# A change to a kernel

A Trainium2 kernel in Tile for eight cores. Each change is traced through the code before it is run; then its result is given, and at the end why.

## The inputs

From the reference program:

~~~python
D_MODEL = 1024
BATCH = 1
SEQ = 256
DEPTH = 2
EPS = 1e-6
Q_BLOCK = 128
RET_HEADS = 4
RET_DK = 128
RET_DV = 256
RET_CHUNK = 128
DIFF_HEADS = 8
DIFF_DH = 64
MLA_HEADS = 16
MLA_Q_LORA = 256
MLA_KV_LORA = 128
MLA_NOPE = 64
MLA_ROPE = 32
MLA_V = 64
ROPE_THETA = 10000.0
REL_BUCKETS = 32
REL_MAX_DIST = 128
D_FF = 4 * D_MODEL
N_BRANCH = 3
RET_QK_W = RET_HEADS * RET_DK
RET_V_W = RET_HEADS * RET_DV
DIFF_QK_W = 2 * DIFF_HEADS * DIFF_DH
DIFF_V_W = DIFF_HEADS * 2 * DIFF_DH
MLA_QH = MLA_NOPE + MLA_ROPE
MLA_KVH = MLA_NOPE + MLA_V
MLA_V_W = MLA_HEADS * MLA_V
IN_SPLITS = (RET_QK_W, RET_QK_W, RET_V_W, RET_V_W,
             DIFF_QK_W, DIFF_QK_W, DIFF_V_W,
             MLA_Q_LORA, MLA_KV_LORA, MLA_ROPE,
             N_BRANCH * D_MODEL)
D_IN = sum(IN_SPLITS)
kernel_name = 'hybrid_gated_retention_diffattn_mla_block'
_drawn_inputs = setup_float32
def setup_float32(seed: int = 0) -> dict:
    key = jax.random.key(0)
    ks = jax.random.split(key, 32)
    f32 = jnp.float32
    def w(k, shape, fan_in):
        return jax.random.normal(k, shape, f32) * fan_in ** -0.5
    def gain(k, shape):
        return 1.0 + 0.05 * jax.random.normal(k, shape, f32)
    L = DEPTH
    return {
        'x': jax.random.normal(ks[0], (BATCH, SEQ, D_MODEL), f32),
        'rel_bias': 0.5 * jax.random.normal(ks[1], (REL_BUCKETS, DIFF_HEADS), f32),
        'pre_mix_g': gain(ks[2], (L, D_MODEL)),
        'w_in': w(ks[3], (L, D_MODEL, D_IN), D_MODEL),
        'w_ret_o': w(ks[4], (L, RET_V_W, D_MODEL), RET_V_W),
        'lambda_q1': 0.1 * jax.random.normal(ks[5], (L, DIFF_DH), f32),
        'lambda_k1': 0.1 * jax.random.normal(ks[6], (L, DIFF_DH), f32),
        'lambda_q2': 0.1 * jax.random.normal(ks[7], (L, DIFF_DH), f32),
        'lambda_k2': 0.1 * jax.random.normal(ks[8], (L, DIFF_DH), f32),
        'diff_subln_g': gain(ks[9], (L, 2 * DIFF_DH)),
        'w_diff_o': w(ks[10], (L, DIFF_V_W, D_MODEL), DIFF_V_W),
        'mla_q_norm_g': gain(ks[11], (L, MLA_Q_LORA)),
        'w_mla_uq': w(ks[12], (L, MLA_Q_LORA, MLA_HEADS * MLA_QH), MLA_Q_LORA),
        'mla_kv_norm_g': gain(ks[13], (L, MLA_KV_LORA)),
        'w_mla_ukv': w(ks[14], (L, MLA_KV_LORA, MLA_HEADS * MLA_KVH), MLA_KV_LORA),
        'w_mla_o': w(ks[15], (L, MLA_V_W, D_MODEL), MLA_V_W),
        'w_out': w(ks[16], (L, D_MODEL, D_MODEL), D_MODEL),
        'post_mix_g': gain(ks[17], (L, D_MODEL)),
        'pre_mlp_g': gain(ks[18], (L, D_MODEL)),
        'w_up': w(ks[19], (L, D_MODEL, D_FF), D_MODEL),
        'w_down': w(ks[20], (L, D_FF, D_MODEL), D_FF),
        'post_mlp_g': gain(ks[21], (L, D_MODEL)),
    }
def setup_float32(seed=0):
    import zlib
    import numpy as np
    out = dict(_drawn_inputs(seed))
    spreads = {}
    factors = {'mla_q_norm_g': 5.84, 'mla_kv_norm_g': 3.135}
    for name, (base, spread) in spreads.items():
        noise = np.random.default_rng([zlib.crc32(name.encode()), seed]).standard_normal(out[name].shape)
        drawn = base * np.exp(spread * noise) if base else spread * noise
        out[name] = __import__('jax').numpy.asarray(drawn.astype(out[name].dtype))
    for name, factor in factors.items():
        out[name] = (out[name] * factor).astype(out[name].dtype)
    return out
def setup_inputs():
    return {k: jnp.asarray(v).astype(jnp.bfloat16) for k, v in setup_float32(0).items()}
~~~

## The kernel

This version passes the check below. Parts that the changes do not touch are left out, as marked.

~~~python
import math
import ml_dtypes
import numpy as np
import concourse.bass as bass
from concourse import mybir
BF = mybir.dt.bfloat16
F32 = mybir.dt.float32
F16 = mybir.dt.float16
FR = mybir.dt.float32r
AF = mybir.ActivationFunctionType
OP = mybir.AluOpType
GROUPS = [list(range(8))]
EPS = 1e-6
NEG = -1e30
C8 = ("core_a", "core_b", "hbm")
OFF_RQ, OFF_RK, OFF_RV, OFF_RG = 0, 512, 1024, 2048
OFF_DQ, OFF_DK, OFF_DV = 3072, 4096, 5120
OFF_LAT, OFF_GATE = 6144, 6560
def input_shard_spec():
    return {
        "w_ret_o": (None, None, C8),
        "w_diff_o": (None, None, C8),
        "w_mla_o": (None, None, C8),
        "w_out": (None, C8, None),
        "w_up": (None, None, C8),
        "w_down": (None, C8, None),
        "w_mla_uq": (None, None, C8),
        "w_mla_ukv": (None, None, C8),
    }
def _consts():
# ... lines 31 to 74 left out
    for r in range(8):
        cols = np.concatenate([np.arange(16 * r, 16 * r + 16), 128 + np.arange(16 * r, 16 * r + 16)])
        kt[r, :, 0:32] = np.tile(mt[0:32], (2, 1))[:, cols]
        kt[r, :, 32:64] = np.tile(mt[32:64], (2, 1))[:, cols]
    return bf.astype(ml_dtypes.bfloat16), fc.astype(np.float16), mt.astype(f), dt.astype(np.float16), kt
LOG = []
class Sched:
    HOP = {"same": 0.12, "cross": 0.22}
    def __init__(self, banks):
        self.free = {}
        self.chains = []
        self.ev = {}
        self.banks = [[0.0, i] for i in range(banks)]
        self.dma = 0.0
        self.filler = None
    def add(self, prio, gen, t0=0.0):
        self.chains.append(dict(prio=prio, gen=gen, ready=t0, pend=t0, eng=None, cur=None, waiting=None))
# ... lines 92 to 109 left out
    def shared(self, kw, eng):
        return max((t + 0.15 for b in kw.get("rd", kw.get("free", ())) for e, t in b.acc.items() if e != eng), default=0.0)
# ... lines 112 to 160 left out
            eng, dur, fn = c["pick"]
            kw = c["cur"][4]
            if eng == "PE" and self.filler is not None:
                self.filler(self.free.get(eng, 0.0), st)
            self.free[eng] = st + dur
            LOG.append((round(st,2), round(st+dur,2), eng, c["prio"], getattr(c["gen"],"__name__","?"), round(c["ready"],2)))
            for b in kw.get("alloc", ()):
                self.banks.sort()
                b.i = self.banks.pop(0)[1]
            fn()
            end = st + dur
            for b in kw.get("rd", kw.get("free", ())):
                b.acc[eng] = end
            for b in kw.get("free", ()):
                self.banks.append([end, b.i])
            if kw.get("side"):
                c["pend"] = max(c["pend"], end)
            else:
                c["ready"] = end
                c["pend"] = max(c["pend"], end)
                c["eng"] = eng
            if "post" in kw:
                kw["post"](end)
            if not self.advance(c):
                live.remove(c)
        return max(self.free.values())
PRIO = {
    "pre": [4.58, 3.61, 5.2, 0.63],
    "lat": [0.06, 2.18, -0.28, -0.07],
    "vals": [4.31, -0.21, 1.65, 5.05],
    "diff_in": [5.06, 2.25, -0.36, -0.6],
    "diff": [-0.62, 4.81, -0.19, 0.85],
    "mla": [4.33, 3.56, 0.4, 0.93],
    "ret": [0.4, 4.82, 1.56, 3.4],
    "gates": [4.08, 5.17, 3.29, 3.44],
    "wo": [4.21, 2.5, 4.44, 3.05],
    "outp": [0.23, 1.46, 4.99, 0.22],
    "post_mix": [0.38, 0.69, 4.56, 4.58],
    "mlp": [-0.21, 0.4, 4.61, -0.81],
    "down": [0.13, 2.0, 5.25, 4.71],
}
ORDER = [["lat", "s1", "dq", "ml", "dk", "s5", "s2", "rv", "s6", "rt", "s3", "dv", "rqk", "rg", "gg", "out", "o", "s4", "up", "down"],
         ["lat", "dq", "rg", "ml", "gg", "rqk", "dk", "dv", "o", "rv", "out", "up", "down"]]
class Bk:
    i = None
    def __init__(self):
        self.acc = {}
def kernel(tc, ins, outs):
    nc = tc.nc
    out = outs[0]
    pid = nc.sync.partition_id()
    pidv = nc.vector.partition_id()
    pida = nc.scalar.partition_id()
    nc.scalar.preload_act_table_set("natural_log_exp_and_others")
    bf_np, fc_np, mt_np, dt_np, kt_np = _consts()
    d_bf = nc.inline_tensor(bf_np, name="k_bf")
    d_fc = nc.inline_tensor(fc_np, name="k_fc")
    d_mt = nc.inline_tensor(mt_np, name="k_mt")
    d_dt = nc.inline_tensor(dt_np, name="k_dt")
    d_kt = nc.inline_tensor(kt_np, name="k_kt")
    scratch = nc.dram_tensor("bias_scratch", [128, 384], BF)
    from contextlib import ExitStack
    es = ExitStack()
    es_c = ExitStack()
    with es:
        es.enter_context(es_c)
        cp = es.enter_context(tc.sbuf_pool(name="cp", bufs=1))
        ps = es.enter_context(tc.psum_pool(name="ps", bufs=1))
        cache = {}
        def T(name, shape, dtype=F32):
            if name not in cache:
                cache[name] = cp.tile(list(shape), dtype, name=name)
            return cache[name]
        NB = 7
        BANK = [ps.tile([128, 512], F32, name=f"bank{i}") for i in range(8)]
        SC = Sched(NB)
        def pv(b, shape=(128, 512), dtype=F32):
            a = BANK[b.i][:]
            if dtype != F32:
                a = a.bitcast(dtype)
            n = 1
            for s in shape[1:]:
                n *= s
            a = a[0:shape[0], 0:n]
            if len(shape) == 3:
                a = a.rearrange("p (a b) -> p a b", b=shape[2])
            elif len(shape) == 4:
                a = a.rearrange("p (a b c) -> p a b c", b=shape[2], c=shape[3])
            return a
        def PE(n, cols, fn, **kw):
            return ("op", "PE", n * max(0.026, cols * 0.000514), fn, kw)
        def AC(cols, fn, extra=0.0, **kw):
            return ("op", "ACT", 0.1 + cols / 1200 + extra, fn, kw)
        def DV(cols, fn, rate=1, **kw):
            return ("op", "DVE", 0.07 + cols / (960 * rate), fn, kw)
        def CP(o, i, cols, scale=None, **kw):
            if scale is None:
                alt = lambda: nc.vector.tensor_copy(o(), i())
            else:
                alt = lambda: nc.vector.tensor_scalar(out=o(), in0=i(), scalar1=scale, scalar2=None, op0=OP.mult)
            kw["alt"] = [("DVE", 0.07 + cols / 960, alt)]
            return ("op", "ACT", 0.1 + cols / 1200, lambda: act(o(), i(), AF.Copy, **({} if scale is None else dict(scale=scale))), kw)
        def PO(dur, fn, **kw):
            return ("op", "POOL", dur, fn, kw)
        def act(o, i, f, **kw):
            return nc.scalar.activation(out=o, in_=i, func=f, **kw)
        tt = nc.vector.tensor_tensor
        ts = nc.vector.tensor_scalar
        stt = nc.vector.scalar_tensor_tensor
        mm = nc.tensor.matmul
        cpv = nc.vector.tensor_copy
        RV = [{}, {}]
        FIN = [None, None]
        sem_of, box = {}, {}
        def open_block(l):
            es_c.close()
            new = []
            def buf(ll, key, shape, dtype, shared=True):
                nm = "_".join(str(k) for k in key)
                RV[ll][key] = T(f"rv_{nm}" + ("" if shared else f"_{ll}"), shape, dtype)
                new.append((ll, key))
            for t in range(2):
                if l == 1:
                    buf(0, ("e4", t), [128, 1024], BF, False)
                buf(l, ("h", t), [128, 8, 128], BF)
                buf(l, ("lat", t), [128, 8, 64], FR)
                for b in range(3):
                    buf(l, ("e1", b, t), [128, 8, 128], BF)
# ... lines 289 to 293 left out
        def open_final():
            es_c.close()
            for t in range(2):
                FIN[t] = T(f"rv_e1_0_{t}", [128, 8, 128], BF)
            start_block([("fin", t) for t in range(2)], "sf")
        def start_block(new, stream):
            aps = [dst(k) for k in new]
            box["cc"] = es_c.enter_context(tc.collective(replica_groups=GROUPS, shared_outs=aps, sems=len(new), stream=stream))
            for k, r in zip(new, box["cc"].sems):
                sem_of[k] = r
        def dst(key):
            return FIN[key[1]][:].rearrange("p a b -> p (a b)") if key[0] == "fin" else RV[key[0]][key[1]][:]
        def SEND(key, src, pat="R p f -> S p R f", kind="repeat"):
            def fn():
                cc, d, r = box["cc"], dst(key), sem_of[key]
                inc = cc.remote_dma_broadcast_einops(d, src(), remote_sem=r, **{kind: pat}, **(dict(sizes={"m": 16}) if "(m j)" in pat else {}))
                cc.wait_inc(r, inc, acquire=[d])
            def post(end):
                st = slot(end + 0.45, 0.73)
                SC.ev["rv", key] = (st + 0.73 + 0.25, "x")
            return PO(0.15, fn, side=True, post=post)
        queued = []
        def slot(at, us):
            st = max([at] + [q[0] + q[1] for q in queued[-8:] if q[3] <= at] + [b + u for b, u in sent[-4:]])
            sent.append((st, us))
            for q in queued[-8:]:
                if q[3] > at:
                    q[0] += us
                    if q[2] in SC.ev:
                        SC.ev[q[2]] = (SC.ev[q[2]][0] + us, "x")
            SC.dma = max(SC.dma, st) + us
            return st
        sent = []
        loads, ends, every = [], [], []
        def ld(o, i, us, depth=3):
            def fn():
                with nc.allow_non_contiguous_dma(reason="one column of a small table"):
                    d = nc.sync.dma_start(out=o(), in_=i())
                if depth > 7:
                    return
                if len(loads) >= depth:
                    tc.add_manual_dep(d.ins, loads[-depth].ins.name,
                                      mybir.DependencyInfo(mybir.DependencyClass.Sync, mybir.DependencyReason.DATA),
                                      reason="few loads in flight")
                loads.append(d)
            return us, fn
        def LD(ev, o, i, us, depth=3):
            us, fn = ld(o, i, us, depth)
            def post(end):
                st = max(end + 0.65, SC.dma)
                SC.dma = st + us
                queued.append([st, us, ev, end + 0.65])
                every.append(st + us + 0.9)
                if depth < 8:
                    ends.append(st + us + 0.9)
                SC.ev[ev] = (st + us + 1.0, "x")
                SC.free["SP"] = max(end, ends[-depth] if depth < 8 and len(ends) >= depth else 0.0, every[-8] if len(every) > 7 else 0.0)
            return ("op", "SP", 0.46 if us < 1.2 else 0.72, fn, dict(side=True, post=post))
        W = [{}, {}]
        def loader(l):
            w = W[l]
            A = ins["w_in"][l].rearrange("(kt p) n -> p kt n", p=128)
            depth = 3 if l else 4
            def halves(key, o, i, us):
                n = o().shape[1] // 2
                for k in range(2):
                    yield LD((key, l) if k else (key, l, "half"), lambda: o()[:, k * n:k * n + n], lambda: i()[:, k * n:k * n + n],
                             us / 2, depth)
            def cols(key, o, off, n=128, mul=None):
                yield from halves(key, o, lambda: A[:, :, bass.ds((pid * 128 if mul is None else mul) + off, n)], 1.456)
            def after(key):
                return ("wait", ("done", key, 0)) if l else ("join",)
            w["lat"] = T("wlat", [128, 8, 416], BF)
            w["dqk"] = T("wdqk", [128, 2, 8, 128], BF)
            w["v"] = T("wv", [128, 8, 384], BF)
            w["rqk"] = T("wrqk", [128, 2, 8, 128], BF)
            w["g"] = T("wg", [128, 4, 8, 128], BF)
            seg = {}
            def segment(f):
                seg[f.__name__] = f
            @segment
            def lat():
                yield after("lat")
                for i in range(2):
                    yield LD(("lat", i, l), lambda: w["lat"][:, i * 4:i * 4 + 4], lambda: A[:, i * 4:i * 4 + 4, OFF_LAT:OFF_GATE], 1.29)
            @segment
            def dq():
                yield after("dqk")
                yield from cols("dq", lambda: w["dqk"][:, 0], OFF_DQ)
            @segment
            def dk():
                yield after("dqk")
                yield from cols("dk", lambda: w["dqk"][:, 1], OFF_DK)
            @segment
            def s1():
                if l == 0:
                    yield from small
            @segment
            def s2():
                if l == 0:
                    yield ("wait", "brow")
                    yield LD("scratch", lambda: scratch[:, :], lambda: brow[:, 0:384], 0.28, 8)
            @segment
            def s3():
                if l == 0:
                    sv = scratch[:, :].flatten()[127:127 + 128 * 383].rearrange("(q l) -> q l", l=383)[:, 0:256]
                    yield ("wait", "scratch")
                    yield LD("bias", lambda: B[:], lambda: sv, 0.18, 8)
            @segment
            def s4():
                if l == 0:
                    yield from small2[:3]
            @segment
            def s5():
                if l == 0:
                    yield from small2[3:]
            @segment
            def s6():
                if l == 0:
                    yield LD("mt", lambda: mt[64:128, :], lambda: d_mt[:, :], 0.2, 8)
            @segment
            def dv():
                yield after("v")
                yield from cols("dv", lambda: w["v"][:, :, 0:128], OFF_DV)
            @segment
            def rv():
                yield after("v")
                yield from cols("rv", lambda: w["v"][:, :, 128:384], OFF_RV, 256, (pid // 2) * 256)
            @segment
            def ml():
                w["uq"] = T(f"wuq{l}", [128, 2, 192], BF)
                yield LD(("uq", l), lambda: w["uq"][:], lambda: ins["w_mla_uq"][l].rearrange("(kt p) n -> p kt n", p=128), 0.55, 8)
                w["ukv"] = T(f"wukv{l}", [128, 256], BF)
                yield LD(("ukv", l), lambda: w["ukv"][:], lambda: ins["w_mla_ukv"][l], 0.2, 8)
            @segment
            def rqk():
                yield after("rqk")
                yield from cols("rq", lambda: w["rqk"][:, 0], OFF_RQ, 128, (pid // 2) * 128)
                yield from cols("rk", lambda: w["rqk"][:, 1], OFF_RK, 128, (pid // 2) * 128)
            @segment
            def rt():
                if l == 0:
                    yield LD("fc", lambda: fc[:], lambda: d_fc[:, :], 0.38, 8)
                    yield LD("dmask", lambda: dmask[:], lambda: d_dt[bass.ds(pid // 2, 1)].rearrange("a p q -> (a p) q"), 0.28, 8)
            @segment
            def rg():
                yield after("g")
                yield from cols("rg", lambda: w["g"][:, 0], OFF_RG)
            @segment
            def gg():
                yield after("g")
                for b in range(3):
                    yield from cols(f"g{b}", lambda: w["g"][:, 1 + b], OFF_GATE + 1024 * b)
            @segment
            def o():
                yield after("o")
                w["o"] = T("wo", [128, 3, 8, 128], BF)
                for b, nm in enumerate(("w_diff_o", "w_ret_o", "w_mla_o")):
                    yield from halves(f"o{b}", lambda: w["o"][:, b], lambda: ins[nm][l].rearrange("(p kt) n -> p kt n", p=128), 0.76)
            @segment
            def out():
                yield after("out")
                w["out"] = T("wout", [128, 1024], BF)
                yield LD(("out", l), lambda: w["out"][:], lambda: ins["w_out"][l], 0.76)
            @segment
            def up():
                w["up"] = T(f"wup{l}", [128, 8, 512], BF)
                up = ins["w_up"][l].rearrange("(kt p) n -> p kt n", p=128)
                for i in range(4):
                    yield LD(("up", i, l), lambda: w["up"][:, i * 2:i * 2 + 2], lambda: up[:, i * 2:i * 2 + 2], 0.8, depth)
            @segment
            def down():
                w["down"] = T(f"wdown{l}", [128, 4, 1024], BF)
                dn = ins["w_down"][l].rearrange("(kt p) n -> p kt n", p=128)
                for i in range(4):
                    yield LD(("down", i, l), lambda: w["down"][:, i:i + 1], lambda: dn[:, i:i + 1], 0.8, depth)
            for nm in ORDER[l]:
                yield from seg[nm]()
            if l:
                yield ("wait", ("done", "lat", 1, 0), ("done", "lat", 1, 1))
                yield LD("gt", lambda: w["lat"][:].rearrange("p a b -> p (a b)")[:, 0:1024],
                         lambda: ins["post_mlp_g"][1:2, :].to_broadcast([128, 1024]), 0.76, 8)
            yield ("set", ("loads", l))
        xrow = T("xrow", [32, 1024], BF)
        x0 = ins["x"][0]
        for t in range(2):
            nc.sync.dma_start(out=xrow[t * 16:t * 16 + 16, :], in_=x0[bass.ds(pid * 16 + 128 * t, 16), :])
        cb = T("cb", [128, 1024], BF)
        nc.scalar.dma_start(out=cb[:], in_=d_bf[:, :])
        gv = [T("gv0", [16, 128], BF), T("gv1", [48, 128], BF), T("gv2", [8, 128], BF)]
        def gl(i, row, n, nm):
            return gv[i][row:row + n, :], ins[nm][:, :].flatten().rearrange("(r c) -> r c", c=128)
        nc.scalar.dma_start(out=gv[0][:], in_=gl(0, 0, 16, "pre_mix_g")[1])
        small = [LD("s0", lambda: gl(2, 2, 4, "mla_q_norm_g")[0], lambda: gl(2, 2, 4, "mla_q_norm_g")[1], 0.05, 8),
                 LD("s1", lambda: gl(2, 6, 2, "mla_kv_norm_g")[0], lambda: gl(2, 6, 2, "mla_kv_norm_g")[1], 0.05, 8),
                 LD("s2", lambda: gl(2, 0, 2, "diff_subln_g")[0], lambda: gl(2, 0, 2, "diff_subln_g")[1], 0.05, 8)]
        small2 = [LD(f"t{i}", lambda i=i, nm=nm: gl(1, 16 * i, 16, nm)[0], lambda i=i, nm=nm: gl(1, 16 * i, 16, nm)[1], 0.05, 8)
                  for i, nm in enumerate(("post_mix_g", "pre_mlp_g", "post_mlp_g"))]
        ident = cb[:, 0:128]
        ones = cb[:, 128:256]
        sel = cb[:, 256:272]
        prot = cb[:, 272:400]
        ohot = cb[0:33, 432:815]
        fc = T("fc", [128, 512], F16)
        mt = T("mt", [128, 256])
        dmask = T("dmask", [128, 384], F16)
        ktab = T("ktab", [128, 64])
        lamv = T("lamv", [8, 64], BF)
        rbv = T("rbv", [33, 1], BF)
        nc.vector.memset(rbv[:], NEG)
        small.append(LD("ktab", lambda: ktab[64:128, :], lambda: d_kt[bass.ds(pid, 1)].rearrange("a p q -> (a p) q"), 0.1, 8))
        with nc.allow_non_contiguous_dma(reason="one column of a small table"):
            nc.scalar.dma_start(out=rbv[0:32, :], in_=ins["rel_bias"][:, bass.ds(pida, 1)])
        small2 += [LD(f"l{i}", lambda i=i: lamv[2 * i:2 * i + 2, :], lambda nm=nm: ins[nm][:, :], 0.05, 8)
                   for i, nm in enumerate(("lambda_q1", "lambda_q2", "lambda_k1", "lambda_k2"))]
        open_block(0)
        es.enter_context(tc.manual_schedule(engines={mybir.EngineType.PE, mybir.EngineType.Activation,
                                                     mybir.EngineType.DVE, mybir.EngineType.Pool,
                                                     mybir.EngineType.SP}))
        def fill(a, b):
            gap = b - a
            if a < 20.0:
                return
            n = min(int((gap - 0.2) * 0.75 / 0.131), 48)
            for _ in range(max(n, 0)):
                mm(BANK[7][:, 0:256], lhsT=ident, rhs=cb[:, 0:256], start=True, stop=True)
        epsb = T("epsb", [128, 1])
        nc.vector.memset(epsb[:], EPS)
# ... lines 522 to 531 left out
        twos = twos_t[:]
        LS = [T(f"lsend{t}", [128, 4, 16], FR) for t in range(2)]
        for t in range(2):
            nc.vector.memset(LS[t][:].bitcast(F32), 0.0)
        x = [T(f"x{t}", [128, 8, 16]) for t in range(2)]
        G = T("G", [128, 72])
        cmask = T("cmask", [128, 256])
        nc.vector.memset(cmask[:, 0:128], 0.0)
        onef = T("onef", [64, 128])
        nc.vector.memset(onef[:], 1.0)
        brow = T("dp1", [128, 2, 256], BF)[:].rearrange("p a b -> p (a b)")
        nc.vector.memset(brow[:, 383:384], 0.0)
        B = T("B", [128, 256], BF)
        neglam = T("neglam", [128, 2])
        rcos, rsin = fc[:, 0:256], fc[:, 256:512]
        def gain(base):
            return G[:, base:base + 8].unsqueeze(2).to_broadcast([128, 8, 16])
        def bc(a):
            return a.unsqueeze(1).to_broadcast([128, 8, 16])
        def two(a, p=128):
            return a.unsqueeze(1).to_broadcast([p, 2, 128])
        def tsl(t):
            return slice(t * 128, t * 128 + 128)
        def setup():
            b1, b2 = Bk(), Bk()
            def f():
                xt = pv(b1, (128, 8, 32), BF)
                for fb in range(8):
                    nc.tensor.transpose(xt[:, fb, :], xrow[:, fb * 128:(fb + 1) * 128], ident[0:32, 0:32])
            yield PE(8, 32, f, alloc=[b1])
            def f():
                nc.tensor.transpose(pv(b2, (128, 16), BF), gv[0][:], ident[0:16, 0:16])
            yield PE(1, 72, f, alloc=[b2])
            for t in range(2):
                yield DV(128, lambda: cpv(x[t][:], pv(b1, (128, 8, 32), BF)[:, :, t * 16:t * 16 + 16]), free=[b1] if t else [])
            yield DV(16, lambda: cpv(G[:, 0:16], pv(b2, (128, 16), BF)), free=[b2])
            yield ("set", "x")
        def gains(i, n, o, evs):
            b = Bk()
            yield ("wait", *evs)
            yield PE(1, n, lambda: nc.tensor.transpose(pv(b, (128, n), BF), gv[i][:], ident[0:n, 0:n]), alloc=[b])
            yield DV(n, lambda: cpv(G[:, o:o + n], pv(b, (128, n), BF)), free=[b])
            yield ("set", ("G", i))
        def tables():
            b1 = Bk()
            yield ("wait", "x")
            yield DV(128, lambda: cpv(cmask[:, 128:256], cb[:, 832:960]))
            rbw = T("rbw", [33, 128], BF)
            yield DV(128, lambda: cpv(rbw[:], rbv[:].to_broadcast([33, 128])))
            yield PE(1, 383, lambda: mm(pv(b1)[:, 0:383], lhsT=rbw[:], rhs=ohot, start=True, stop=True), alloc=[b1])
            yield DV(383, lambda: cpv(brow[:, 0:383], pv(b1)[:, 0:383]), free=[b1])
            yield ("set", "brow")
        def lambdas():
            b2, b3 = Bk(), Bk()
            yield ("wait", ("G", 2), "l0", "l1", "l2", "l3")
            yield PE(1, 8, lambda: nc.tensor.transpose(pv(b2, (64, 8), BF), lamv[:], ident[0:8, 0:8]), alloc=[b2])
            lamt, lprod, lexp = T("lamt", [64, 8]), T("lprod", [64, 4]), T("lexp", [128, 4])
            yield DV(8, lambda: cpv(lamt[:], pv(b2, (64, 8), BF)), free=[b2])
            yield DV(8, lambda: tt(out=lprod[:], in0=lamt[:, 0:4], in1=lamt[:, 4:8], op=OP.mult))
            yield PE(1, 16, lambda: mm(pv(b3)[:, 0:4], lhsT=onef[:], rhs=lprod[:], start=True, stop=True), alloc=[b3])
            yield AC(4, lambda: act(lexp[:], pv(b3)[:, 0:4], AF.Exp), free=[b3])
            def f():
                for l in range(2):
                    li = 0.8 - 0.6 * math.exp(-0.3 * l)
                    stt(out=neglam[:, l:l + 1], in0=lexp[:, 2 + l:3 + l], scalar=-li, in1=lexp[:, l:l + 1],
                        op0=OP.add, op1=OP.subtract)
                    ts(out=G[:, 64 + l:65 + l], in0=G[:, 64 + l:65 + l], scalar1=1.0 - li, scalar2=None, op0=OP.mult)
            yield DV(250, f)
            yield ("set", "lambdas")
        def mla_weights(l):
            w = W[l]
            yield ("wait", ("uq", l), ("ukv", l))
            w["uqr"] = T(f"uqr{l}", [128, 2, 2, 128], FR)
            w["ukvr"] = T(f"ukvr{l}", [128, 256], FR)
            u = w["uq"][:].rearrange("p k (h c) -> p k h c", h=2)
            yield PO(0.44, lambda: nc.gpsimd.tensor_copy(w["uqr"][:, :, :, 0:96], u))
            yield PO(0.2, lambda: nc.gpsimd.tensor_scalar(out=w["uqr"][:, :, :, 96:112], in0=u[:, :, :, 80:96], scalar1=-1.0,
                                                          scalar2=0.0, op0=OP.mult, op1=OP.add))
            yield PO(0.2, lambda: nc.gpsimd.tensor_copy(w["uqr"][:, :, :, 112:128], u[:, :, :, 64:80]))
            yield PO(0.35, lambda: nc.gpsimd.tensor_copy(w["ukvr"][:], w["ukv"][:]))
            yield ("set", ("mw", l))
        def lat_weights(l):
            w = W[l]
            yield ("wait", ("lat", 0, l), ("lat", 1, l))
            w["latt"] = T("wlatt", [128, 8, 128], BF)
            def f():
                e = nc.gpsimd if l else nc.vector
                for k in range(2):
                    o = k * 32
                    e.tensor_copy(w["latt"][:, :, o:o + 32], w["lat"][:, :, 384:416])
                    e.tensor_scalar(out=w["latt"][:, :, 64 + o:80 + o], in0=w["lat"][:, :, 400:416], scalar1=-1.0, scalar2=0.0,
                                    op0=OP.mult, op1=OP.add)
                    e.tensor_copy(w["latt"][:, :, 80 + o:96 + o], w["lat"][:, :, 384:400])
            yield PO(1.4, f) if l else DV(500, f)
            yield ("set", ("latw", l))
        S = {}
        def sumsq(src, t, b, extra=None, rd=()):
            sq = T(f"sq{t}", [128, 8, 16], BF)
            yield AC(128, lambda: act(sq[:], src(), AF.Square), rd=rd)
            def f():
                if extra is not None:
                    mm(pv(b)[:, 0:16], lhsT=ones, rhs=extra[:], start=True, stop=False)
                for fb in range(8):
                    mm(pv(b)[:, 0:16], lhsT=ones, rhs=sq[:, fb, :], start=fb == 0 and extra is None, stop=fb == 7)
            yield PE(8, 16, f, alloc=[b])
        def expln(src, n, nm, e, cols, free=()):
            L, r = T(nm + "L", [128, cols]), T(nm + "r", [128, cols])
            yield AC(cols, lambda: act(L[:], src(), AF.Ln, scale=1.0 / n, bias=epsb[:]), 0.09, free=free, rd=free[-1:])
            yield AC(cols, lambda: act(r[:], L[:], AF.Exp, scale=e))
        def pre(l, t):
            yield ("wait", ("xdone", l, t) if l else "x")
            xg, xhl = T(f"xg{t}", [128, 8, 16]), T(f"xhl{t}", [128, 8, 2, 16], BF)
# ... lines 644 to 649 left out
            yield ("set", ("xhl", l, t))
            yield from expln(lambda: pv(b)[:, 0:16], 1024, f"pre{t}", -0.5, 16)
            r = T(f"pre{t}r", [128, 16])
            yield DV(128, lambda: tt(out=h[:], in0=xg[:], in1=bc(r[:]), op=OP.mult))
            yield SEND((l, ("h", t)), lambda: h[:].rearrange("p f j -> p (f j)"))
            def f():
                for k, e in enumerate((eps2, eps2h)):
                    stt(out=em[:, k * 16:k * 16 + 16], in0=pv(b)[:, 0:16], scalar=(2 - k) * EPS / 1024, in1=e[:],
                        op0=OP.mult, op1=OP.add)
            yield DV(100, f, free=[b])
            yield ("set", ("em", l, t))
        def lat(l, t):
            w = W[l]
            yield ("wait", ("xhl", l, t), ("latw", l))
            b, b2 = Bk(), Bk()
            xhl = T(f"xhl{t}", [128, 8, 2, 16], BF)
            def f():
                lp = pv(b, (128, 5, 32))
                for s in range(5):
                    o = lp[:, s, :] if s < 3 else lp[64:128, s, :]
                    for kt in range(8):
                        lw = w["lat"][:, kt, s * 128:s * 128 + 128] if s < 3 else w["latt"][:, kt, (s - 3) * 64:(s - 2) * 64]
                        mm(o, lhsT=lw, rhs=xhl[:, kt].rearrange("p a j -> p (a j)"), start=kt == 0, stop=kt == 7)
            yield PE(40, 32, f, alloc=[b])
# ... lines 674 to 676 left out
            def f():
                v = pv(b, (128, 5, 2, 16))
                cpv(lo[:, 0:3], v[:, 0:3, 1])
                cpv(lo[64:128, 3:5], v[64:128, 3:5, 1])
            yield DV(150, f)
            def f():
                v = pv(b, (128, 5, 2, 16))
                tt(out=u[:, 0:3], in0=v[:, 0:3, 0], in1=lo[:, 0:3], op=OP.add)
                tt(out=u[64:128, 3:5], in0=v[64:128, 3:5, 0], in1=lo[64:128, 3:5], op=OP.add)
# ... lines 686 to 688 left out
            def f():
                m, em = pv(b2), T(f"em{t}", None)
                for o, wt, parts in ((0, ones, (0, 1)), (16, twos, (2,))):
                    mm(m[:, o:o + 16], lhsT=wt, rhs=em[:, o:o + 16], start=True, stop=False)
                    for k in parts:
                        mm(m[:, o:o + 16], lhsT=wt, rhs=sq[:, k, :], start=False, stop=k == parts[-1])
# ... lines 695 to 700 left out
            def f():
                kt = ktab[64:128, :].rearrange("p (a t j) -> p a t j", a=2, t=2)
                g = nc.gpsimd.tensor_tensor
                g(out=k1[64:128, :], in0=u[64:128, 3, :], in1=kt[:, 0, t], op=OP.mult)
                g(out=k2[64:128, :], in0=u[64:128, 4, :], in1=kt[:, 1, t], op=OP.mult)
                g(out=k1[64:128, :], in0=k1[64:128, :], in1=k2[64:128, :], op=OP.add)
                g(out=LS[t][64:128, 3, :], in0=k1[64:128, :], in1=T(f"pre{t}r", [128, 16])[64:128, :], op=OP.mult)
            yield PO(0.6, f, side=True)
            def f():
                for s in range(3):
                    g = G[:, 66 + 2 * l + s:67 + 2 * l + s] if s < 2 else G[:, 70 + l:71 + l]
                    stt(out=LS[t][:, s, :], in0=u[:, s, :], scalar=g, in1=r[:, 0:16] if s < 2 else r[:, 16:32],
                        op0=OP.mult, op1=OP.mult)
# ... lines 714 to 717 left out
        def hv(l, t):
            return RV[l]["h", t][:].rearrange("p r (f j) -> p f r j", f=8)
        def proj(o, wt, l, t):
            for kt in range(8):
                mm(o, lhsT=wt[:, kt, :], rhs=hv(l, t)[:, kt], start=kt == 0, stop=kt == 7)
        DQK = T("dqk", [128, 2, 256], BF)
        RK = T("rk", [128, 256], BF)
        MK = T("mk", [128, 2, 256], FR)
        def arrive(l, t):
            if l and t == 0:
                yield ("wait", ("sent", 0, 0, 1), ("sent", 0, 1, 1), ("sent", 0, 2, 1))
            yield ("wait", ("rv", (l, ("h", t))))
            yield ("set", ("hT", l, t))
        def diff_in(l, t):
            w = W[l]
            yield ("wait", ("hT", l, t), ("dq", l), ("dk", l))
            b = Bk()
            def f():
                for i in range(2):
                    proj(pv(b, (128, 2, 128))[:, i, :], w["dqk"][:, i], l, t)
            yield PE(16, 128, f, alloc=[b])
            yield ("set", ("done", "dqk", l, t))
            yield CP(lambda: DQK[:, :, tsl(t)], lambda: pv(b, (128, 2, 128)), 256, 0.125 ** 0.5, free=[b])
            yield ("set", ("dqk", l, t))
        def vals(l, t):
            w = W[l]
            yield ("wait", ("hT", l, t))
            hc = T(f"hc{t}", [128, 8, 128], BF)
            for i in range(2):
                def f(e):
                    e.tensor_copy(hc[:, i * 4:i * 4 + 4, :].rearrange("p f (r j) -> p f r j", r=8), hv(l, t)[:, i * 4:i * 4 + 4])
                yield DV(512, lambda: f(nc.vector), 4, side=True, alt=[("POOL", 0.56, lambda: f(nc.gpsimd))])
            yield ("join",)
            b = Bk()
            yield ("wait", ("dv", l), ("rv", l))
            def f():
                for kt in range(8):
                    mm(pv(b)[:, 0:384], lhsT=hc[:, kt, :], rhs=w["v"][:, kt, :], start=kt == 0, stop=kt == 7)
# ... lines 756 to 760 left out
        def sigm(e, b, lo, hi):
            n = hi - lo
            yield AC(n, lambda: act(e[:, lo:hi], pv(b)[:, lo:hi], AF.Exp, scale=-1.0))
            def f(g):
                g.tensor_scalar(out=e[:, lo:hi], in0=e[:, lo:hi], scalar1=1e18, scalar2=0.0, op0=OP.min, op1=OP.add)
            yield DV(n, lambda: f(nc.vector), 2, alt=[("POOL", 0.1 + n * 0.0009, lambda: f(nc.gpsimd))])
            yield AC(n, lambda: act(e[:, lo:hi], e[:, lo:hi], AF.Ln, bias=oneb[:]))
            yield AC(n, lambda: act(e[:, lo:hi], e[:, lo:hi], AF.Exp, scale=-1.0))
        def gates0(l, t):
            w = W[l]
            yield ("wait", ("hT", l, t), ("rg", l))
            b = Bk()
            e = T(f"ge{t}", [128, 512])
# ... lines 774 to 785 left out
            yield DV(1, lambda: None, free=[b2])
        def gates(l, t):
            if l == 0:
                yield from gates0(l, t)
                return
            w = W[l]
            yield ("wait", ("hT", l, t), ("rg", l), ("g0", l), ("g1", l), ("g2", l))
            b = Bk()
            e = T(f"ge{t}", [128, 512])
# ... lines 795 to 802 left out
        def softmax(Sv, n, bias, scale, nm, t, frees, l=0):
# ... lines 804 to 814 left out
            def f():
                nc.vector.reciprocal(rr[:], ss[:])
                if nm == "d":
                    tt(out=rr[:, 1:2], in0=rr[:, 1:2], in1=neglam[:, l:l + 1], op=OP.mult)
            yield DV(100, f)
            for c in range(2):
                def f(e):
                    e.tensor_scalar(out=dg[:, c, :], in0=ident, scalar1=rr[:, c:c + 1], scalar2=0.0, op0=OP.mult, op1=OP.add)
                yield DV(100, lambda: f(nc.vector), side=True, alt=[("POOL", 0.25, lambda: f(nc.gpsimd))])
            yield ("join",)
        def diff(l, t):
            n = 128 * (t + 1)
            yield ("wait", ("dqk", l, 0), ("dqk", l, t), "bias", "lambdas")
            bs = [Bk(), Bk()]
            def f():
                for c in range(2):
                    mm(pv(bs[c])[:, 0:n], lhsT=DQK[c * 64:c * 64 + 64, 0, tsl(t)], rhs=DQK[c * 64:c * 64 + 64, 1, 0:n],
                       start=True, stop=True)
# ... lines 833 to 836 left out
            def f():
                for kb in range(t + 1):
                    for c in range(2):
                        mm(pv(b)[:, kb * 128:kb * 128 + 128], lhsT=p[:, c, kb * 128:kb * 128 + 128], rhs=dg[:, c, :],
                           start=c == 0, stop=c == 1)
# ... lines 842 to 846 left out
            def f():
                for kb in range(t + 1):
                    mm(pv(o)[:, 0:128], lhsT=T(f"v{kb}", None)[:, 0:128], rhs=at[:, kb * 128:kb * 128 + 128],
                       start=kb == 0, stop=kb == t)
# ... lines 851 to 860 left out
            yield ("set", ("sent", l, 0, t))
        def ret(l, t):
            w = W[l]
            n = 128 * (t + 1)
            yield ("wait", ("hT", l, t), ("rq", l), ("rk", l), "fc", "dmask")
            b, b2 = Bk(), Bk()
            def f():
                for i in range(2):
                    proj(pv(b, (128, 2, 128))[:, i, :], w["rqk"][:, i], l, t)
# ... lines 870 to 881 left out
            def f():
                for kb in range(t + 1):
                    for i, r in enumerate((t1, t2)):
                        mm(pv(b3)[:, kb * 128:kb * 128 + 128], lhsT=RK[:, tsl(kb)], rhs=r[:, 0], start=i == 0, stop=i == 1)
# ... lines 886 to 890 left out
            def f():
                for hh in range(2):
                    for kb in range(t + 1):
                        mm(pv(o, (128, 2, 128))[:, hh, :], lhsT=T(f"v{kb}", None)[:, 128 + hh * 128:256 + hh * 128],
                           rhs=at[:, kb * 128:kb * 128 + 128], start=kb == 0, stop=kb == t)
# ... lines 896 to 899 left out
            def f():
                for hh in range(2):
                    mm(pv(m)[:, 0:128], lhsT=ones, rhs=sq[:, hh, :], start=hh == 0, stop=hh == 1)
# ... lines 903 to 907 left out
            def f(e):
                e.tensor_tensor(out=ra[:], in0=ro[:], in1=T(f"rn{t}r", None)[:], op=OP.mult)
# ... lines 910 to 912 left out
        def mla(l, t):
            w = W[l]
            n = 128 * (t + 1)
            yield ("wait", ("rv", (l, ("lat", t))), ("mw", l), "mt")
            if l and t == 0:
                yield ("wait", ("sent", 0, 2, 1))
            lv = RV[l]["lat", t][:].rearrange("p r (s j) -> p s r j", s=4)
            lc = T(f"lc{t}", [128, 128], BF)
            def f():
                for i in range(2):
                    nc.gpsimd.tensor_copy(MK[64:128, i, tsl(t)].rearrange("p (r j) -> p r j", r=8), lv[64:128, 3])
            yield PO(0.5, f, side=True)
            def f(e):
                e.tensor_copy(lc[:].rearrange("p (r j) -> p r j", r=8), lv[:, 2])
            yield DV(128, lambda: f(nc.vector), side=True, alt=[("POOL", 0.23, lambda: f(nc.gpsimd))])
            b, b2, b3 = Bk(), Bk(), Bk()
            def f():
                for i in range(2):
                    mm(pv(b2, (128, 2, 128))[:, i, :], lhsT=w["ukvr"][:, i * 128:i * 128 + 128], rhs=lv[:, 2], start=True, stop=True)
            yield PE(3, 128, f, alloc=[b2])
            yield CP(lambda: MK[0:64, :, tsl(t)], lambda: pv(b2, (128, 2, 128))[0:64], 256, side=True, free=[b2])
            def f():
                for i in range(2):
                    for kt in range(2):
                        mm(pv(b, (128, 2, 128))[:, i, :], lhsT=w["uqr"][:, kt, i, :], rhs=lv[:, kt], start=kt == 0, stop=kt == 1)
            yield PE(6, 128, f, alloc=[b])
            Q = T(f"mq{t}", [128, 2, 128], FR)
# ... lines 940 to 947 left out
            def f():
                for i in range(2):
                    mm(pv(s, (128, 2, 256))[:, i, 0:n], lhsT=Q[:, i, :], rhs=MK[:, i, 0:n], start=True, stop=True)
            yield PE(2, n, f, alloc=[s])
            def f():
                mm(pv(b3)[:, 0:128].rearrange("p (h e) -> p h e", h=2), lhsT=lc[:],
                   rhs=w["ukv"][:].rearrange("p (h e) -> p h e", h=2)[:, :, 64:128], start=True, stop=True)
# ... lines 955 to 963 left out
            def f():
                for i in range(2):
                    for kb in range(t + 1):
                        mm(pv(b4, (128, 2, 256))[:, i, kb * 128:kb * 128 + 128], lhsT=p[:, i, kb * 128:kb * 128 + 128],
                           rhs=dg[:, i, :], start=True, stop=True)
# ... lines 969 to 972 left out
            def f():
                for i in range(2):
                    for kb in range(t + 1):
                        mm(pv(b5)[i * 64:i * 64 + 64, 0:128], lhsT=T(f"mv{kb}", None)[:, i * 64:i * 64 + 64],
                           rhs=at[:, i, kb * 128:kb * 128 + 128], start=kb == 0, stop=kb == t)
# ... lines 978 to 981 left out
            yield ("set", ("sent", l, 2, t))
        def wo(l, b, t):
            w = W[l]
            yield ("wait", ("rv", (l, ("e1", b, t))), ("ge", l, t), (f"o{b}", l))
            k = Bk()
            def f():
                for r8 in range(8):
                    mm(pv(k)[:, 0:128], lhsT=w["o"][:, b, r8, :], rhs=RV[l]["e1", b, t][:, r8, :], start=r8 == 0, stop=r8 == 7)
# ... lines 990 to 1008 left out
            if last:
                yield ("set", ("mg", l, t))
        def outp(l, t):
            w = W[l]
            yield ("wait", ("mg", l, t), ("out", l))
            snd = T(f"snd{t}", [128, 1024], BF)
            b = [Bk(), Bk()]
            for hf in range(2):
                yield PE(1, 512, lambda: mm(pv(b[hf]), lhsT=T(f"ms1{t}", None)[:], rhs=w["out"][:, hf * 512:hf * 512 + 512],
                                            start=True, stop=True), alloc=[b[hf]])
                yield CP(lambda: snd[:, hf * 512:hf * 512 + 512], lambda: pv(b[hf]), 512, free=[b[hf]], side=True)
            yield ("join",)
            yield ("set", ("done", "out", l, t))
            yield SEND((l, ("e2", t)), lambda: snd[:], "R (S p) f -> S (R p) f", "rearrange")
        def reduce(l, kind, t, b):
            yield ("wait", ("rv", (l, (kind, t))))
            def f():
                for fb in range(8):
                    mm(pv(b, (128, 8, 16))[:, fb, :], lhsT=RV[l][kind, t][:, fb * 128:fb * 128 + 128], rhs=sel, start=True, stop=True)
            yield PE(8, 16, f, alloc=[b])
        def post_mix(l, t):
            b, bm = Bk(), Bk()
            Y = lambda: pv(b, (128, 8, 16))
# ... lines 1032 to 1057 left out
        def opener():
            yield ("wait", ("xsent", 0, 0), ("xsent", 0, 1))
            yield PO(0.1, lambda: open_block(1))
            yield ("set", ("open", 0))
            yield ("wait", ("sent4", 1, 0), ("sent4", 1, 1))
            yield PO(0.1, open_final)
            yield ("set", "openf")
        def mlp(l, t):
            w = W[l]
            yield ("wait", ("rv", (l, ("x", t))), ("up", 2, l), ("up", 3, l))
            xv = RV[l]["x", t][:].rearrange("p r (f j) -> p f r j", f=8)
            b = S.setdefault(("ub", l, t), [Bk(), Bk()])
            for half in range(2):
                for i in range(2):
                    ct = half * 2 + i
                    def f():
                        for kt in range(8):
                            mm(pv(b[half], (128, 2, 128))[:, i, :], lhsT=w["up"][:, kt, ct * 128:ct * 128 + 128], rhs=xv[:, kt],
                               start=kt == 0, stop=kt == 7)
                    yield PE(8, 128, f, alloc=[] if i else [b[half]])
                yield ("set", ("ups", l, t, half))
        def mlp_act(l, t, half):
            yield ("wait", ("ups", l, t, half))
            b = S["ub", l, t][half]
            us, ur = T(f"us{t}", [128, 4, 128], BF), T(f"ur{half}{t}", [128, 2, 128], BF)
            yield AC(256, lambda: act(ur[:], pv(b, (128, 2, 128)), AF.Relu), free=[b])
            yield DV(256, lambda: tt(out=us[:, half * 2:half * 2 + 2], in0=ur[:], in1=ur[:], op=OP.mult), 2)
            yield ("set", ("us", l, t, half))
        def mlp_down(l, t):
# ... lines 1087 to 1090 left out
            b = [Bk(), Bk()]
            yield ("wait", ("down", 2, l), ("down", 3, l), ("rv", (l, ("e2", t))))
            def part(hf, cts):
                def f():
                    for ct in cts:
                        mm(pv(b[hf]), lhsT=us[:, ct, :], rhs=w["down"][:, ct, hf * 512:hf * 512 + 512], start=ct == 0, stop=ct == 3)
                return f
            for hf in range(2):
# ... lines 1099 to 1112 left out
            Y = lambda: pv(bk, (128, 8, 16))
# ... lines 1114 to 1124 left out
        def final(t):
            xhl = T(f"xhl{t}", [128, 8, 2, 16], BF)
            wl = W[1]["lat"][:].rearrange("p a b -> p (a b)")
            yg = wl[:, 1024 + t * 1024:2048 + t * 1024]
            bf = [Bk(), Bk()]
            yield ("wait", ("x12", t), "gt")
            def f():
                for fb in range(8):
                    mm(pv(bf[fb // 4], (16, 512))[:, fb % 4 * 128:fb % 4 * 128 + 128], lhsT=xhl[:, fb, 0, :], rhs=ident,
                       start=fb % 4 == 0, stop=False)
            yield PE(8, 128, f, alloc=bf)
            bk, bm = Bk(), Bk()
# ... lines 1137 to 1139 left out
                yield DV(512, lambda: tt(out=yg[:, hf * 512:hf * 512 + 512], in0=RV[1]["e4", t][:, hf * 512:hf * 512 + 512],
                                         in1=wl[:, hf * 512:hf * 512 + 512], op=OP.mult), 2, side=True)
            yield ("wait", ("r4", 1, t))
            yield AC(128, lambda: act(sq[:], pv(bk, (128, 8, 16)), AF.Square), free=[bk])
            def f():
                mm(pv(bm)[:, 0:16], lhsT=ones, rhs=T(f"e4q{t}", None)[:], start=True, stop=False)
                for fb in range(8):
                    mm(pv(bm)[:, 0:16], lhsT=ones, rhs=sq[:, fb, :], start=False, stop=fb == 7)
            yield PE(9, 16, f, alloc=[bm])
            mL, r, selr = T(f"plL{t}", [128, 16]), T(f"plr{t}", [128, 16]), T(f"selr{t}", [128, 16], BF)
            yield AC(16, lambda: act(mL[:], pv(bm)[:, 0:16], AF.Ln, scale=1.0 / 1024), free=[bm])
            yield AC(16, lambda: act(r[:], mL[:], AF.Exp, scale=-0.5))
            yield DV(16, lambda: tt(out=selr[:], in0=sel, in1=r[:], op=OP.mult))
            yield ("join",)
            fs = T(f"snd{t}", None)[0:16, :]
            for hf in range(2):
                yield PE(1, 512, lambda: mm(pv(bf[hf], (16, 512)), lhsT=selr[:], rhs=yg[:, hf * 512:hf * 512 + 512],
                                            start=False, stop=True))
                yield CP(lambda: fs[:, hf * 512:hf * 512 + 512], lambda: pv(bf[hf], (16, 512)), 512, free=[bf[hf]], side=True)
            yield ("join",)
            yield ("wait", "openf")
            yield SEND(("fin", t), lambda: fs, "R p f -> S (R p) f")
        def done(l):
            for k in ("lat", "dqk", "v", "rqk", "g", "o", "out"):
                for j in (("o0", "o1", "o2") if k == "o" else (k,)):
                    yield ("wait", ("done", j, l, 0), ("done", j, l, 1))
                yield ("set", ("done", k, l))
        SC.free["SP"] = 10.6
        SC.dma = 11.76
        T0 = 11.5
        SC.filler = fill
        SC.add(0, loader(0), 10.6)
        SC.add(0, setup(), T0)
        SC.add(0.6, tables(), 12.8)
        SC.add(2.9, lambdas(), T0)
        SC.add(3, gains(1, 48, 16, ("t0", "t1", "t2")), T0)
        SC.add(0.5, gains(2, 8, 64, ("s0", "s1", "s2")), T0)
        for l in range(2):
            SC.add(8, mla_weights(l), T0)
            SC.add(1, lat_weights(l), T0)
            for t in range(2):
                for nm, g in (("pre", pre), ("lat", lat), ("vals", vals), ("diff_in", diff_in), ("diff", diff), ("mla", mla),
                              ("ret", ret), ("gates", gates), ("outp", outp), ("post_mix", post_mix), ("mlp", mlp), ("down", mlp_down)):
                    SC.add(l * 10 + PRIO[nm][2 * l + t], g(l, t))
                SC.add(l * 10, arrive(l, t))
                for half in range(2):
                    SC.add(l * 10, mlp_act(l, t, half))
                for b in range(3):
                    SC.add(l * 10 + PRIO["wo"][2 * l + t], wo(l, b, t))
        SC.add(0, done(0))
        SC.add(0, opener())
        def second():
            yield ("wait", ("loads", 0))
            yield from loader(1)
        SC.add(0, second())
        end = SC.run()
        print("modelled", end)
        [print("EV", round(v[0],2), k) for k, v in sorted(SC.ev.items(), key=lambda z: z[1][0])]
        [print("OP", *o) for o in LOG]
        for t in range(2):
            nc.sync.dma_start(out=out[0, tsl(t), :], in_=dst(("fin", t)))
~~~

## The check

Each version is built for the chip and then run in the instruction-level simulator with its race detector on. The run must end, and the outputs must be finite and agree with the reference within bounds. A version can fail by a data race, a semaphore race, a deadlock, NaN or inf, wrong values, a read of memory that it has not written, or a refusal by the build. The simulator fills memory that was never written with NaN and refuses most reads of bytes that still belong to an earlier tile. Tile gives a tile its slot at its first write; tiles of one tag take their slots in the order in which the code first writes them, while other ready work may be reordered; a deadlock over slots is found when the kernel is built. The race detector takes semaphore waits and drains, with what follows from them, as order. Queue order serves between TensorE's matmuls and transposes, except in the row-tile case below; on another engine it does not order a compute instruction's write after an earlier compute instruction's read, whatever the distance. It also counts as data races, when nothing orders them, two engines on one PSUM bank and 32-partition quadrant, reads included; two matmuls from different row tiles of one tiling mode into one bank and quadrant; and two Pool instructions in which different Q7 cores both read or both write the same 16 partitions, the cores being counted from each operand's start partition. A wait on an engine's compute instruction covers its earlier compute instructions. Most reads of SBUF or PSUM bytes last written under another tensor's name are refused, padding included.

## Change 1, to the kernel above

~~~diff
--- before.py
+++ after.py
@@ -476,8 +476,8 @@
             yield ("set", ("loads", l))
         xrow = T("xrow", [32, 1024], BF)
         x0 = ins["x"][0]
-        for t in range(2):
-            nc.sync.dma_start(out=xrow[t * 16:t * 16 + 16, :], in_=x0[bass.ds(pid * 16 + 128 * t, 16), :])
+        nc.sync.dma_start(out=xrow[:].rearrange("(t j) d -> t j d", t=2),
+                          in_=x0.rearrange("(t r j) d -> r t j d", t=2, r=8)[bass.ds(pid, 1)].rearrange("r t j d -> (r t) j d"))
         cb = T("cb", [128, 1024], BF)
         nc.scalar.dma_start(out=cb[:], in_=d_bf[:, :])
         gv = [T("gv0", [16, 128], BF), T("gv1", [48, 128], BF), T("gv2", [8, 128], BF)]
@@ -1164,11 +1164,11 @@
                 for j in (("o0", "o1", "o2") if k == "o" else (k,)):
                     yield ("wait", ("done", j, l, 0), ("done", j, l, 1))
                 yield ("set", ("done", k, l))
-        SC.free["SP"] = 10.6
-        SC.dma = 11.76
-        T0 = 11.5
+        SC.free["SP"] = 10.15
+        SC.dma = 11.3
+        T0 = 11.3
         SC.filler = fill
-        SC.add(0, loader(0), 10.6)
+        SC.add(0, loader(0), 10.15)
         SC.add(0, setup(), T0)
         SC.add(0.6, tables(), 12.8)
         SC.add(2.9, lambdas(), T0)
~~~

### Trace

1. The diff has two hunks.
   - Hunk 1 replaces two `nc.sync.dma_start` loads, each of 16 rows into `xrow[t*16:t*16+16, :]`, by one load. Its destination is `xrow[:].rearrange("(t j) d -> t j d", t=2)`. Its source is a rearranged `x0` sliced by `bass.ds(pid, 1)`. It touches the tile `xrow` ([32, 1024] bf16, 32 partitions) and the input `x`.
   - Hunk 2 alters `SC.free["SP"]` from 10.6 to 10.15, `SC.dma` from 11.76 to 11.3, `T0` from 11.5 to 11.3, and the start time of `loader(0)` from 10.6 to 10.15. It names no buffer, but it feeds the emission order that `Sched` models.

2. Source indices. `x0 = ins["x"][0]` is [256, 1024]. Under `"(t r j) d -> r t j d"` with t=2 and r=8, j = 256/16 = 16. Row = t*128 + r*16 + j. The strides in elements are r: 16384, t: 131072, j: 1024, d: 1. The slice `[bass.ds(pid, 1)]` gives [1, 2, 16, 1024] at offset pid*16384. The old source for t began at row `pid * 16 + 128 * t`. For pid=3 the old rows are 48..63 and 176..191; the new rows are 0*128+48+j and 128+48+j. They agree, and for pid=7 the last row is 128+112+15 = 255, inside the input.

3. Does the merge `"r t j d -> (r t) j d"` hold on strides? Here r has size 1 and t has size 2 with stride 131072. A merge of a size-1 dim needs no stride match if the view drops unit dims; a strict check would want stride(r) = 2*131072, and 16384 is not that. The kernel prints the same kind of merge elsewhere: `d_dt[bass.ds(pid // 2, 1)].rearrange("a p q -> (a p) q")`. There stride(a) = p*q, so it merges even under a strict check. That line therefore does not settle the question for this stride. An access pattern is a list of [step, count] pairs, and merging (1, 2) yields one pair [131072, 2] whatever the unit dim's step. Whether the builder simplifies so is unknown behaviour and remains a residual risk.

4. Destination. `xrow[:]` has partition step one row, count 32, then d. `"(t j) d -> t j d"` gives [[16 rows, 2], [row, 16], [1, 1024]]: dim 0 steps 16 partitions and dim 1 steps one partition. Does the DMA honour a partition step in a non-leading dim? The Trainium skill's DMA page has a row on exactly this: an SBUF-side pattern whose non-leading dim steps whole partitions "builds and runs but mis-addresses", because the DGE takes the partition from dim 0 only and applies later steps inside that partition's row. Its example is the form `(k p) f -> p k f`; here the view is `(t j) d -> t j d`, with the order kept, but the non-leading dim j still steps whole partitions.

5. Could the destination collapse first? The steps 16*row x 2 and row x 16 are contiguous, so a builder that merges adjacent dims could return [row, 32]. The source, though, has steps 131072 and 16384/16 = 1024 for t and j, which do not merge: 16*1024 is not 131072. A paired balancing of the two sides would then keep the split, or the destination may be kept as 32 partitions with the shapes differing. The printed code does not show which. If the split stays, partitions 0 and 16 are addressed and 15 further rows of each run along the partition.

6. What does each case do when simulated? In the split case with chip addressing, rows beyond j=0 land past the 2048 bytes of `xrow` in partitions 0 and 16. Then `nc.tensor.transpose(xt[:, fb, :], xrow[:, ...], ident[0:32, 0:32])` reads partitions 1..15 and 17..31 never written, so NaN or a refused read. With flat addressing in the simulator, all 32 rows are written properly and the transpose is right. A builder check could also refuse the form. The page says neuron-cc rejects only the plain transposed form, and this is not that form.

7. Ordering of the load. The reader is the first transpose in `setup`, which depends on `xrow` through Tile's tracking; one DMA now stands where two stood, and both halves belong to one tile. The DMA's count of engines falls to at most 2 by the slowest dim, still a full increment of 16. That closes ordering.

8. Hunk 2. The times enter `LD` only through modelled starts and `SC.free`; `fn()` runs in an order that respects `("wait", ...)` events. `ld`'s manual dependencies are among earlier loads: `loads[-depth]`. A changed order could alter bank assignment through `self.banks`, but `b.i` is taken by the allocating op, and Tile tracks accesses of each `BANK` tile. `fill` uses `BANK[7]` alone, outside `NB = 7`. `run` and `advance` are partly left out. `tables` keeps 12.8 and waits for `"x"`. Pool and SP order stays subject to the waits.

9. Weighing. Hunk 2 closes by the event waits. The deciding place is the destination `xrow[:].rearrange("(t j) d -> t j d", t=2)`: the stated DMA rule takes the partition from dim 0 alone, leaving 30 of 32 partitions unwritten before the transpose reads them. The forecast is a read of unwritten memory, with a real chance that the pattern is taken flat and passes.

Verdict before the run: it reads memory that it has not written, or goes out of bounds (chance of passing: 46 in 100).

### Result

The version read memory that it had not written, or went out of bounds.

~~~text
concourse.bass_interp.WorkerFailure: Worker process crashed during simulation: 1 (exit code 1), 3 (exit code 1), 4 (exit code 1), 6 (exit code 1), 7 (exit code 1), 8 (exit code 1)
Worker 1 raised ValueError: xrow_115: access pattern [[16384, 2], [1, 16384]] at element offset 0, with 2-byte elements, spans bytes [0, 32768) of each partition, counted from the tensor's first byte there, but the tensor's bytes there are [0, 2048). On trn2 a run past the end does not wrap into the next partition: it lands on whatever is allocated after the tensor in the same one. Keep the access inside the tensor, or allocate one tensor that covers the whole range
(The other workers' errors are in this exception's `raised`, and on stderr.)
~~~

## Trying a fix

Steps 4 to 6 found this fault: in `xrow_115`'s pattern `[[16384, 2], [1, 16384]]`, j is folded into bytes [0, 32768), past 2048. The repair leaves j alone on dim 0 and puts t in the free dimension, which keeps one load.

~~~diff
--- before.py
+++ after.py
@@ -475,8 +475,8 @@
                          lambda: ins["post_mlp_g"][1:2, :].to_broadcast([128, 1024]), 0.76, 8)
             yield ("set", ("loads", l))
-        xrow = T("xrow", [32, 1024], BF)
+        xrow = T("xrow", [16, 2, 1024], BF)
         x0 = ins["x"][0]
-        nc.sync.dma_start(out=xrow[:].rearrange("(t j) d -> t j d", t=2),
-                          in_=x0.rearrange("(t r j) d -> r t j d", t=2, r=8)[bass.ds(pid, 1)].rearrange("r t j d -> (r t) j d"))
+        nc.sync.dma_start(out=xrow[:],
+                          in_=x0.rearrange("(t r j) d -> r j t d", t=2, r=8)[bass.ds(pid, 1)].rearrange("r j t d -> (r j) t d"))
         cb = T("cb", [128, 1024], BF)
         nc.scalar.dma_start(out=cb[:], in_=d_bf[:, :])
@@ -558,6 +558,7 @@
                 xt = pv(b1, (128, 8, 32), BF)
                 for fb in range(8):
-                    nc.tensor.transpose(xt[:, fb, :], xrow[:, fb * 128:(fb + 1) * 128], ident[0:32, 0:32])
-            yield PE(8, 32, f, alloc=[b1])
+                    for t in range(2):
+                        nc.tensor.transpose(xt[:, fb, t * 16:t * 16 + 16], xrow[:, t, fb * 128:(fb + 1) * 128], ident[0:16, 0:16])
+            yield PE(16, 16, f, alloc=[b1])
             def f():
                 nc.tensor.transpose(pv(b2, (128, 16), BF), gv[0][:], ident[0:16, 0:16])
~~~

Each of 16 partitions now receives two 2048-byte rows inside its own 4096 bytes, and r merges with j because 16384 is 16 times 1024. Sixteen transposes fill the same 8 by 32 columns of `xt` in pairs of aligned words, so the copies into `x[t]` stay right. The tile takes 2048 bytes more per partition, and the altered modelled times may reorder operations and uncover a second fault; both risks look small. Chance of passing: 86 in 100.

The patched version passed the check.

The run confirms that the patched version keeps one load of `x` and passes with the altered start times in place; it was not run on a chip. The patch cures the fault and adds no wait. It gives up eight 32-row transposes for sixteen 16-row ones, and 2048 bytes more per partition. The second hunk was never run alone, so it is not proven by itself. No other printed load shows the slip.

## Why change 1 failed

A DMA takes the partition of its SBUF side from dim 0 alone, and applies each later step inside that partition's row; only a destination walked through a DGE shape register is exempt, and this one is not. The rule is in the Trainium skill's DMA page; the page records on trn2 that such a load builds, runs and lands in unrelated bytes, so on a chip it would go wrong with no refusal. Before the change each load wrote `xrow[t * 16:t * 16 + 16, :]`, whose dim 0 steps one row.

The trace in hindsight. Step 4 decided it. Step 6 gave the wrong first symptom: "partitions 1..15 and 17..31 never written, so NaN or a refused read". The message instead refuses the DMA's own access, before any transpose is named. Step 9 repeats it: "The forecast is a read of unwritten memory"; the reported event is an access out of bounds.

The result settles two doubts. The size-1 merge in step 3 was accepted, since the run reached simulation. Steps 5 and 6 left balancing and flat addressing open: t stayed separate, j and d joined, and the simulator does not wrap. For hunk 2, step 8 rested partly on left-out lines; the patched version passed with that hunk in place.

To carry over. When the SBUF side of a DMA, source or destination, is a rearranged view, as when several loads are merged into one, check that only dim 0 of the SBUF view steps partitions, and that the later dims together fit in one partition's bytes of the tile.
